# A change to a kernel

A Trainium2 kernel in raw Bass. Each change is traced through the code before it is run; then its result is given, and at the end why.

## The inputs

From the reference program:

~~~python
D_MODEL = 1024
BATCH = 1
SEQ = 256
DEPTH = 2
DEC_BATCH = 1
DEC_SEQ = 256
PAST_LEN = 128
N_EVEN = (DEPTH + 1) // 2
N_ODD = DEPTH // 2
EPS = 1e-6
SSD_HEADS = 16
SSD_HEAD_DIM = 64
SSD_INNER = SSD_HEADS * SSD_HEAD_DIM
SSD_GROUPS = 2
SSD_HPG = SSD_HEADS // SSD_GROUPS
SSD_STATE = 128
SSD_CONV = 3
SSD_CHUNK = 128
SSD_CONV_DIM = SSD_INNER + 2 * SSD_GROUPS * SSD_STATE
MLA_HEADS = 8
MLA_Q_LORA = 256
MLA_KV_LORA = 128
MLA_NOPE = 128
MLA_ROPE = 64
MLA_V = 128
MLA_QBLOCK = 128
ROPE_THETA = 10000.0
EVEN_IN = SSD_INNER + SSD_CONV_DIM + 2 * SSD_HEADS + MLA_Q_LORA + MLA_KV_LORA + MLA_ROPE
EVEN_MIX = SSD_INNER + MLA_HEADS * MLA_V
GLA_HEADS = 4
GLA_KEY = D_MODEL // 2
GLA_VAL = D_MODEL
GLA_HK = GLA_KEY // GLA_HEADS
GLA_HV = GLA_VAL // GLA_HEADS
GLA_GATE_RANK = 16
GLA_GATE_NORM = 16.0
GLA_CHUNK = 64
ODD_IN = 2 * GLA_KEY + 2 * GLA_VAL + 2 * GLA_GATE_RANK
D_FF = 2816
FFN_CONV = 3
kernel_name = 'hybrid_ssd_mla_gla_encoder'
~~~

The reference program's inputs, by name, type and shape:

~~~text
x_prompt: float32 [1, 256, 1024]
x_sample: float32 [1, 256, 1024]
hyb_w_in: float32 [1, 1024, 3040]
ssd_conv_w: float32 [1, 3, 1536]
ssd_conv_b: float32 [1, 1536]
ssd_a_log: float32 [1, 2, 16]
ssd_dt_bias: float32 [1, 2, 16]
ssd_d: float32 [1, 16]
ssd_norm_w: float32 [1, 1024]
mla_q_norm_w: float32 [1, 256]
mla_w_qb: float32 [1, 256, 1536]
mla_kv_norm_w: float32 [1, 128]
mla_w_kvb: float32 [1, 128, 2048]
hyb_w_out: float32 [1, 2048, 1024]
gla_w_in: float32 [1, 1024, 3104]
gla_w_gk2: float32 [1, 2, 16, 512]
gla_b_gk: float32 [1, 2, 512]
gla_norm_w: float32 [1, 256]
gla_w_out: float32 [1, 1024, 1024]
ffn_w_in: float32 [2, 1024, 5632]
ffn_conv_w: float32 [2, 3, 5632]
ffn_conv_b: float32 [2, 5632]
ffn_w_out: float32 [2, 2816, 1024]
norm_w: float32 [2, 4, 1024]
~~~

## The kernel

This version passes the check below. Parts that the changes do not touch are left out, as marked.

~~~python
# ... lines 1 to 3 stand in the diff
from concourse import mybir
F32, F32R = mybir.dt.float32, mybir.dt.float32r
ACT, ALU, AX = mybir.ActivationFunctionType, mybir.AluOpType, mybir.AxisListType
P = 128
D = 1024
KD = D // P
SEQ, NREQ = 256, 2
T = SEQ * NREQ
NBLK = T // P
# ... lines 13 to 15 left out
QLORA, NOPE, ROPE, MHEADS = 256, 128, 64, 8
QSCALE = float(NOPE + ROPE) ** -0.5
GLA_HEADS, CH = 4, 64
# ... lines 19 to 24 stand in the diff
          ("gin", 25, (KD,)), ("gout", 8, (KD,)), ("fin1", 2 * FF, (KD,)), ("fout1", 24, FOUT_PARTS)]
BASE, BLOCKS, _at = {}, [], 0
for _n, _c, _k in STREAM:
    BASE[_n] = _at
# ... lines 29 to 36 left out
    slot, after, loads, split_at = [], [], [], {}
# ... lines 38 to 52 left out
SLOT, AFTER, LOADS, SPLIT_AT = _slots()
# ... lines 54 to 57 left out
PAIRS = KD // 2
TURN = {0: 2, 1: 3, 2: 2, 3: 4}
GROUPED = {2: 4}
# ... lines 61 to 67 stand in the diff
CCOLS = {"ident": 0, "never": 128, "seldup": 384, "selrot": 512}
NCONST = 640
NEVER = -2.0 ** 30
def build_program(nc, x_in, w_stream, w_gk, params, consts, rope, glac, out):
    ctx = ExitStack()
    with ctx:
        sems = {}
        def sem(name):
            if name not in sems:
                sems[name] = ctx.enter_context(nc.semaphore(name))
            return sems[name]
        def sb(name, cols, dtype=F32, stack=ctx, parts=P):
            return stack.enter_context(nc.sbuf_tensor(name, [parts, cols], dtype))
        xres = sb("xres", KD * T)
        raw, wlo, whi = [], [], []
# ... lines 83 to 91 left out
        ubuf = [sb(f"ubuf{i}", T) for i in range(2)]
        with ExitStack() as s:
            xtok_late = sb("xtok1", NBLK * T, F32, s)
# ... lines 95 to 100 stand in the diff
        ones = sb("ones", SEQ)
        small = sb("small", 16)
        with ExitStack() as s:
            xw_hi = sb("xw_hi", KD * T, F32R, s)
            xw_lo = sb("xw_lo", KD * T, F32R, s)
# ... lines 106 to 109 left out
        with ExitStack() as s:
            sb("to_xw_chunk_4", 4 * T, F32, s)
            gsq = [sb(f"gsq{i}", T, F32, s) for i in range(4)]
            sb("to_att", 4 * T, F32, s)
            att = [sb(f"att{i}", NREQ * 2 * SEQ, F32, s) for i in range(2)]
        sb("xw_region", 2 * KD * T)
        with ExitStack() as s:
# ... lines 117 to 120 left out
            cosin = sb("cosin", 2 * T, F32, s)
            cst = sb("cst", NCONST - P, F32, s)
# ... lines 123 to 163 left out
            for i in range(SLOTS, MORE_SLOTS):
                slot(i, s)
# ... lines 166 to 171 stand in the diff
                with ExitStack() as q2:
                    wgk = sb("wgk", 2 * 4 * P, F32, q2)
                    lr = sb("lr", T, F32, q2)
                vtok = sb("vtok", NBLK * D, F32, q)
                lr_r = sb("lr_r", T, F32R, q)
                gl = sb("gl", 2 * GLA_HEADS * T, F32, q)
# ... lines 178 to 180 left out
                with ExitStack() as q2:
                    qx = [sb(f"qx{i}", NREQ * P, F32, q2) for i in range(2)]
                    sb("to_vtok", 4 * P, F32, q2)
                wgk_r = sb("wgk_r", 2 * 4 * P, F32R, q)
# ... lines 185 to 193 stand in the diff
        def ck(t, c, n=1):
            return t[:, bass.ds(c * T, n * T)]
        def ckr(t, c, r, n=1):
            return t[:].rearrange("p (c r s) -> p c r s", r=NREQ, s=SEQ)[:, c:c + n, r]
        def of_request(t, r, n=SEQ):
            return t[:, r * n:(r + 1) * n]
        def prm(name, c=0):
            return par[:, bass.ds(PCOLS[name] + c, 1)]
        def con(name, n=P):
            return cst[:, CCOLS[name] - P:CCOLS[name] - P + n]
        def req(ap):
            return ap.rearrange("p (r s) -> p r s", r=NREQ)
# ... lines 206 to 221 left out
        w_hi, w_lo, mm = sem("w_hi"), sem("w_lo"), sem("mm_block")
        def turns(eng, t0, t1, body):
            for t in range(t0, t1):
                body(t, t)
# ... lines 226 to 230 left out
                sp.wait_ge(sem("gla_s"), 2 * GLA_HEADS)
# ... lines 232 to 244 left out
        def his(act, at):
            for f in SPLIT_AT.get(at, ()):
                hi(act, f)
# ... lines 248 to 468 left out
        def dve_res(dve, k, m_tile):
# ... lines 470 to 490 left out
            def add(r, i):
# ... lines 492 to 512 left out
        def dve_res_low(dve, k, r, c):
            dve.wait_ge(sem("res_hi"), of("res_hi", k) + r * KD + c + 1)
            nc.vector.scalar_tensor_tensor(out=ckr(xw_lo, c, r)[:, 0], in0=ckr(xres, c, r)[:, 0],
# ... lines 516 to 522 stand in the diff
            nc.vector.tensor_tensor(wgk_r[low, :], wgk[low, :], wgk_r[low, :].bitcast(F32), ALU.subtract).then_inc(
                sem("gate_w"), 1)
        def dve_res_rstd(dve, k, sqx):
            for r in range(NREQ):
                dve.wait_ge(sem("res_sq"), of("res_sq", k) + (r + 1) * PAIRS)
                nc.vector.tensor_reduce(of_request(sqacc, r),
                                        sqx[:].rearrange("p (c r s) -> p r s c", c=KD, r=NREQ)[:, r], AX.X,
                                        ALU.add).then_inc(sem("res_red"), 1)
            dve.wait_ge(sem("res_sd"), of("res_sd", k) + 1)
            nc.vector.reciprocal(small[:, 12:16], small[:, 12:16]).then_inc(sem("res_rs"), 1)
# ... lines 533 to 535 left out
        def act_start(act):
            hi(act, 0)
            act.wait_ge(sem("par_in"), 16)
            for r in range(NREQ):
                for c in range(KD):
                    if c % 2 == 0:
                        act.wait_ge(sem(f"x_in{r * PAIRS + c // 2}"), 16)
                    nc.scalar.activation(ckr(xw_hi, c, r)[:, 0], ckr(xres, c, r)[:, 0], ACT.Copy,
                                         scale=prm("norm", x_norm(-1) + c)).then_inc(sem("res_hi"), 1)
# ... lines 545 to 640 left out
        def pe_hin(pe):
            base = BASE["hin"]
            pe_start(pe, [hbank(j) for j in range(3)])
            def block(j):
                if j == 22:
                    pe.wait_ge(sem("cb_set"), NBLK)
                elif j == 23:
                    pe.wait_ge(sem("hin_u"), 22)
                elif 5 <= j <= 20:
                    pe.wait_ge(sem("hin_u"), j - 2)
                product(pe, base + j, hbank(j)[:], xw_hi, xw_lo,
                        beside={1: lambda: pe_res_sums(pe, -1), 6: lambda: pe_res_spread(pe, -1)} if j == 3 else None)
# ... lines 653 to 659 stand in the diff
            for j in range(2 * SIDE, 24):
                block(j)
                if 0 <= j - TURN0 < NBLK:
# ... lines 663 to 669 left out
        def act_hin(act):
            base = BASE["hin"]
            def conv(t, ft):
                for u in range(2):
# ... lines 674 to 677 left out
                    nc.scalar.activation(cbuf[u][:], ubuf[u][:], ACT.Identity, bias=prm("cb", c),
                                         scale=prm("cw", 12 + c)).then_inc(sem("hin_mid"), 1)
# ... lines 680 to 726 left out
        def dve_hin(dve):
# ... lines 728 to 733 left out
            def first(u):
                dve.wait_ge(mm, base + 2 * CONV0 + u + 1)
                scaled(dve, ubuf[u][:], hbank(2 * CONV0 + u)).then_inc(sem("hin_u"), 1)
            dve_dt(dve, first)
            def conv(t, ft):
                for u in range(2):
                    c = 2 * t + u - 4
                    if c >= 2:
                        dve.wait_ge(mm, base + 2 * t + u + 1)
                        dve.wait_ge(sem("hin_taps"), 2 * c - 2)
                        scaled(dve, ubuf[u][:], hbank(2 * t + u)).then_inc(sem("hin_u"), 1)
                for u in range(2):
                    c = 2 * t + u - 4
                    dve_taps(dve, ubuf[u], cbuf[u], "cw", 12, c, "hin_mid", "hin_taps", c)
# ... lines 748 to 754 stand in the diff
                dve.wait_ge(mm, base + j + 1)
# ... lines 756 to 759 left out
                scaled(dve, ubuf[u][:], hbank(j)).then_inc(sem("hin_u"), 1)
# ... lines 761 to 782 left out
        def act_dt(act):
            act.wait_ge(sem("hin_u"), 1)
            nc.scalar.activation(cbuf[2][0:64, :], mq[0:64, 0:T], ACT.Abs,
                                 bias=prm("dtb")[0:64]).then_inc(sem("dt_act"), 1)
# ... lines 787 to 855 left out
        def dve_dt_by_token(dve):
            dve.wait_ge(sem("dt_T"), 1)
# ... lines 858 to 864 stand in the diff
            nc.scalar.activation(never_r[:], con("never", 2 * P), ACT.Copy).then_inc(sem("picks"), 1)
# ... lines 866 to 1101 left out
        def act_mla_deviation(act):
            act.wait_ge(sem("dt_dve"), 12)
            for i, n in enumerate((P, QLORA)):
                act.wait_ge(sem("mla_ss"), i + 1)
                nc.scalar.activation(cbuf[2 + i][:], bank[6 + i][:], ACT.Sqrt, bias=prm("eps"),
                                     scale=1.0 / n).then_inc(sem("mla_sd"), 1)
# ... lines 1108 to 1121 left out
        def act_mla_prep(act):
            act.wait_ge(sem("mla_n"), 3)
            act.wait_ge(sem("ssd_y"), 8)
            for i in range(2):
                nc.scalar.activation(ck(qn_hi, i), ck(mq, 2 + i), ACT.Copy, scale=prm("qn", i)).then_inc(
                    sem("mla_hi"), 1)
            act.wait_ge(sem("ssd_y"), 12)
            nc.scalar.activation(ckv_hi[:], ck(mq, 1), ACT.Copy, scale=prm("kvn")).then_inc(sem("mla_hi"), 1)
        def dve_mla_low(dve):
            for i, (dst, src, w) in enumerate(((ck(qn_lo, 0), ck(qn_hi, 0), prm("qn", 0)),
# ... lines 1132 to 1134 left out
                nc.vector.scalar_tensor_tensor(out=dst, in0=ck(mq, 1 + (i + 1) % 3), scalar=w, in1=src.bitcast(F32),
                                               op0=ALU.mult, op1=ALU.subtract).then_inc(sem("mla_lo"), 1)
        def pe_mla_prep(pe):
            pe.wait_ge(sem("ssd_both"), HEADS - 1)
# ... lines 1139 to 1145 stand in the diff
                                        ALU.mult).then_inc(sem("mla_kd"), 1)
        def dve_mla_prep(dve):
            dve.wait_ge(sem("mla_kd"), 2)
            dve.wait_ge(sem("ssd_y"), 16)
            nc.vector.tensor_tensor(kre[:], kr_part[0][:], kr_part[1][:], ALU.add).then_inc(sem("mla_kd"), 1)
# ... lines 1151 to 1160 left out
        def pe_mla(pe):
# ... lines 1162 to 1164 left out
            def queries(i, u):
# ... lines 1166 to 1246 left out
            def values(n, frees=False):
                i, u = n // 2, n % 2
                pe.wait_ge(sem("mla_act"), made(i, 4))
                if n >= 2:
                    pe.wait_ge(sem("mla_olo"), n - 1)
                for r in range(NREQ):
                    pe.wait_ge(sem("mla_pT_dve" if r else "mla_pT_act"), n + 1)
                    for kb in range(2):
                        at = (2 * r + kb) * 2 * P + u * P
                        last = nc.tensor.matmul(bank[6 + u][:, r * SEQ:(r + 1) * SEQ], vp[i % 2][:, at:at + P],
                                                probT[:, r * T + kb * SEQ:r * T + (kb + 1) * SEQ],
                                                start=kb == 0, stop=kb == 1)
                        if frees and r == 0 and kb == 0:
                            last.then_inc(mm, 1)
                last.then_inc(sem("mla_o"), 1)
# ... lines 1262 to 1317 left out
            def outs(n):
                act.wait_ge(sem("mla_o"), n + 1)
                nc.scalar.activation(ck(co_hi, n), bank[6 + n % 2][:], ACT.Copy).then_inc(sem("mla_ohi"), 1)
# ... lines 1321 to 1355 left out
        def dve_mla(dve):
# ... lines 1357 to 1387 left out
            def outs(n):
                dve.wait_ge(sem("mla_ohi"), n + 1)
                nc.vector.tensor_tensor(ck(co_lo, n), bank[6 + n % 2][:], ck(co_hi, n).bitcast(F32),
                                        ALU.subtract).then_inc(sem("mla_olo"), 1)
# ... lines 1392 to 1415 left out
            turned(MHEADS - 1)
            outs(MHEADS - 1)
# ... lines 1418 to 1431 stand in the diff
            def gate(t):
                if t:
                    pe.wait_ge(sem("gate_min"), t)
                else:
                    pe.wait_ge(sem("gate_w"), 2)
# ... lines 1437 to 1467 stand in the diff
                if t:
                    his(act, base + 2 * t + 1)
                act.wait_ge(sem("gate_mm"), t + 1)
                if ft:
                    act.wait_ge(sem("gate_act"), 3 * t)
                nc.scalar.activation(cbuf[0][:], bank[4][:], ACT.Abs, bias=prm("bgk", t)).then_inc(sem("gate_act"), 1)
                act.wait_ge(sem("gate_act"), 3 * t + 1)
                nc.scalar.activation(cbuf[0][:], cbuf[0][:], ACT.Exp, scale=-1.0).then_inc(sem("gate_act"), 1)
                act.wait_ge(sem("gate_act"), 3 * t + 2)
                if ft:
# ... lines 1478 to 1499 stand in the diff
            return gl[:, t * T:(t + 1) * T].rearrange("p (c x) -> p c x", x=CH)
        def dve_from_middle(dve, t):
            d = t // GLA_HEADS
            at, last = slice(t * NREQ * NCH, (t + 1) * NREQ * NCH), 0 if d else CH - 1
            dve.wait_ge(sem("gate_scan"), t + 1)
            nc.vector.tensor_copy(ends[:, at].unsqueeze(2), chunks_of(t)[:, :, last:last + 1]).then_inc(
                sem("gate_ends"), 1)
            dve.wait_ge(sem("gate_ends"), t + 1)
            early = chunks_of(t)[:, d::2]
            nc.vector.tensor_tensor(early, early, ends[:, at][:, d::2].unsqueeze(2).broadcast_to([P, NREQ * NCH // 2, CH]),
                                    ALU.subtract).then_inc(sem("gate_mid"), 1)
        def dve_carries(dve):
            dve.wait_ge(sem("gate_ends"), G0)
            by_chunk = ends[:].rearrange("p (i c) -> p i c", c=NCH)
            nc.vector.tensor_tensor(carry[:].unsqueeze(2), by_chunk[:, :, 1:2], by_chunk[:, :, 2:3], ALU.add).then_inc(
# ... lines 1515 to 1533 stand in the diff
                        sem("gate_sub"), 1)
                    dve.wait_ge(sem("gate_sub"), t + 1)
                    nc.vector.tensor_tensor_scan(out=way(d, gl[:, bass.ds(t * T, T)]),
                                                 data0=way(d, gmask[:, d:d + T]), data1=way(d, ubuf[0][:]),
                                                 initial=0.0, op0=ALU.mult, op1=ALU.add).then_inc(
                                                     sem("gate_scan"), 1)
                return body
            dve.wait_ge(mm, base + 1)
            scaled(dve, lr[:], gbank(0)).then_inc(sem("gin_u"), 1)
            dve.wait_ge(sem("gin_u"), 1)
            nc.vector.tensor_copy(lr_r[:], lr[:]).then_inc(sem("gate_lr"), 1)
            dve.wait_ge(sem("gate_lr"), 1)
# ... lines 1546 to 1593 stand in the diff
            if n == 0:
# ... lines 1595 to 1607 stand in the diff
            return bank[5 if hd == 3 else 4]
        def sbank(d, r):
            return bank[2 * (1 - d) + r]
        def pe_gla(pe):
            def scores(n):
                hd, d = n // 2, n % 2
                pe.wait_ge(sem("gla_kk"), n + 1)
# ... lines 1615 to 1639 stand in the diff
                    for r in range(NREQ):
                        for s in range(2):
                            at = (2 * r + s) * D + hd * 2 * P + w * P
                            last = nc.tensor.matmul(bank[5 + w][:, r * SEQ:(r + 1) * SEQ], vtok[:, at:at + P],
                                                    att[hd % 2][:, (2 * r + s) * SEQ:(2 * r + s + 1) * SEQ],
                                                    start=s == 0, stop=s == 1)
                    last.then_inc(sem("gla_o"), 1)
# ... lines 1647 to 1654 left out
                last.then_inc(sem("gla_ss"), 1)
# ... lines 1656 to 1660 left out
            def outs(hd):
                base = BASE["gout"]
                for c in range(GROUPED[2]):
                    if hd == 0:
                        pe.wait_ge(w_lo, base + c + 1)
                    for k in (2 * hd, 2 * hd + 1):
                        if c == 0:
                            pe.wait_ge(sem("gla_lo"), k + 1)
                        first, last = three(base + c, bank[c][:], ck(xw_hi, k), ck(xw_lo, k), k, k == 0, k == KD - 1)
                    if hd == GLA_HEADS - 1:
                        last.then_inc(mm, 1)
# ... lines 1672 to 1690 left out
            outs(1)
            spread(3)
            outs(2)
# ... lines 1694 to 1707 stand in the diff
                    nc.scalar.activation(ck(gqkv, 8 + 2 * hd + w), bank[5 + w][:], ACT.Copy).then_inc(
                        sem("gla_om"), 1)
                    if hd >= 2:
                        act.wait_ge(sem("gla_ss"), hd - 1)
                    nc.scalar.activation(gsq[2 * (hd % 2) + w][:], bank[5 + w][:], ACT.Square).then_inc(
                        sem("gla_osq"), 1)
            def deviation(hd):
                act.wait_ge(sem("gla_ss"), hd + 1)
                at = slice(hd * NBLK, (hd + 1) * NBLK)
                nc.scalar.activation(gsum[:, at], bank[7][:, at], ACT.Sqrt, bias=prm("eps"),
                                     scale=1.0 / (2 * P)).then_inc(sem("gla_sd"), 1)
            def high(hd):
# ... lines 1720 to 1735 stand in the diff
            cross_scores(2, 1)
            cross_scores(3, 0)
            outs(2)
            deviation(1)
            cross_scores(3, 1)
            act.wait_ge(sem("gla_s"), 8)
# ... lines 1742 to 1751 left out
        def dve_gla(dve):
            dve.wait_ge(mm, BASE["gin"] + 25)
            def gated(hd):
                dve.wait_ge(sem("gla_spread"), hd + 1)
                for w in range(2):
# ... lines 1757 to 1759 left out
                    nc.vector.scalar_tensor_tensor(out=ubuf[w][:], in0=ck(gqkv, 8 + c), scalar=prm("glan", w),
                                                   in1=rstd_bank(hd)[:], op0=ALU.mult, op1=ALU.mult).then_inc(
                                                       sem("gla_fin"), 1)
                    dve.wait_ge(sem("gla_fin"), 2 * c + 1)
                    nc.vector.tensor_tensor(ck(gg, c), ck(gg, c), ubuf[w][:], ALU.mult).then_inc(sem("gla_fin"), 1)
            def blocks(ap):
                return ap.rearrange("p (b x) -> p b x", x=P)[:, 0::3]
            def own_scores(hd, d):
# ... lines 1768 to 1784 stand in the diff
                nc.vector.reciprocal(gsum[:, at], gsum[:, at]).then_inc(sem("gla_rs"), 1)
            def low(hd):
                if hd == 1:
                    dve.wait_ge(sem("gla_lo"), 2)
                dve.wait_ge(sem("gla_o"), 2 * hd + 2)
                for c in (2 * hd, 2 * hd + 1):
                    dve.wait_ge(sem("gla_hi"), c + 1)
                    nc.vector.tensor_tensor(ck(xw_lo, c), ck(gg, c), ck(xw_hi, c).bitcast(F32),
# ... lines 1793 to 1806 stand in the diff
            own_scores(3, 1)
# ... lines 1808 to 1817 left out
        def pool_gla(pool):
            def squares(hd):
# ... lines 1820 to 1827 stand in the diff
            squares(1)
            squares(2)
            pool.wait_ge(sem("gla_s"), 8)
# ... lines 1831 to 1838 left out
        block = ctx.enter_context(nc.Block())
        @block.sync
        def _(sp):
# ... lines 1842 to 1849 left out
            sp.dma_start(ident[:], consts[:, 0:P]).then_inc(sem("ident_in"), 16)
            for f in range(3, TOTAL):
# ... lines 1852 to 1857 left out
                load(sp, f)
            for r in range(NREQ):
                for i in range(PAIRS):
                    if r == NREQ - 1 and i == PAIRS - 1:
# ... lines 1862 to 1875 stand in the diff
            act_out(act, 0, m_hyb)
# ... lines 1877 to 1884 left out
            act_fin(act, 1)
# ... lines 1886 to 1893 stand in the diff
            pool_hin(pool)
# ... lines 1895 to 1904 left out
            m, x = (ckr(t, KD - 2, 1, 2) for t in (m_ffn, xres))
# ... lines 1906 to 1913 stand in the diff
            nc.vector.memset(ones[:], 1.0).then_inc(sem("ones_set"), 1)
# ... lines 1915 to 1949 left out
def _tiles(w, cols):
    kt = w.shape[0] // P
    return w[:, cols].reshape(kt, P, -1, P).transpose(2, 1, 0, 3)
def _by_chunk(v):
    return v.reshape(-1, P).T
def _layout(i):
    a = np.arange
    f32 = np.float32
    sample = {}
# ... lines 1959 to 1966 left out
    queries, keys = [], []
    for h in range(0, MHEADS, 2):
        q_at, kv_at = h * (NOPE + ROPE), h * 2 * P
        nope = [q_at + a(P), q_at + NOPE + ROPE + a(P)]
        rope = np.concatenate([q_at + NOPE + a(ROPE), q_at + 2 * NOPE + ROPE + a(ROPE)])
        queries.append(np.concatenate([_tiles(qb, c)[0] for c in (*nope, rope)], 1))
        keys.append(np.concatenate([kvb[:, kv_at + o:kv_at + o + P].reshape(P, 1, P) for o in (0, 2 * P, P, 3 * P)], 1))
    sample["mla"] = np.concatenate([np.stack(queries), np.stack(keys)], 2)
    sample["hout"] = _tiles(i["hyb_w_out"][0], a(D)).reshape(KD, P, 2, KD, P).transpose(0, 2, 1, 3, 4)
    for l in range(2):
        inner = np.stack([a(FF * P).reshape(FF, P), FF * P + a(FF * P).reshape(FF, P)], 1).reshape(-1)
        sample[f"fin{l}"] = _tiles(i["ffn_w_in"][l], inner)
# ... lines 1979 to 1985 stand in the diff
    wgk = np.zeros((P, 2, 4 * P), f32)
    for d in range(2):
        for part in range(3):
# ... lines 1989 to 1991 left out
    def put(name, v, rows=slice(None)):
        par[rows, PCOLS[name]:PCOLS[name] + v.shape[1]] = v
# ... lines 1994 to 2004 left out
    put("bgk", _by_chunk(i["gla_b_gk"][0]))
    put("glan", _by_chunk(i["gla_norm_w"][0]))
    for l in range(2):
# ... lines 2008 to 2013 stand in the diff
    f32 = np.float32
    n = np.arange(P)
    eye = np.eye(P, dtype=f32)
    up = (n[None, :] >= n[:, None]).astype(f32)
    never = f32(NEVER) * np.concatenate([1 - up.T, 1 - up], 1)
    half = n % ROPE
# ... lines 2020 to 2024 left out
    cst = np.concatenate([eye, never, dup, selrot], 1)
    inv = (f32(1.0) / (f32(10000.0) ** (np.arange(0, ROPE, 2, dtype=f32) / f32(ROPE)))).astype(f32)
    ang = np.arange(SEQ, dtype=f32)[:, None] * inv[None, :]
# ... lines 2028 to 2035 stand in the diff
    nc = bacc.Bacc("TRN2", target_bir_lowering=False, num_devices=1)
    data = _layout({k: np.asarray(v) for k, v in inputs.items()})
    cst, rope, glac = _constants()
# ... lines 2039 to 2049 left out
~~~

## The check

Each version is built for the chip and then run in the instruction-level simulator with its race detector on. The run must end, and the outputs must be finite and agree with the reference within bounds. A version can fail by a data race, a semaphore race, a deadlock, NaN or inf, wrong values, a read of memory that it has not written, or a refusal by the build. The simulator fills memory that was never written with NaN and refuses most reads of bytes that still belong to an earlier tile. The race detector takes semaphore waits and drains, with what follows from them, as order. Queue order serves between TensorE's matmuls and transposes, except in the row-tile case below; on another engine it does not order a compute instruction's write after an earlier compute instruction's read, whatever the distance. It also counts as data races, when nothing orders them, two engines on one PSUM bank and 32-partition quadrant, reads included; two matmuls from different row tiles of one tiling mode into one bank and quadrant; and two Pool instructions in which different Q7 cores both read or both write the same 16 partitions, the cores being counted from each operand's start partition. A wait on an engine's compute instruction covers its earlier compute instructions. Most reads of SBUF or PSUM bytes last written under another tensor's name are refused, padding included.

## Change 1, to the kernel above

~~~diff
--- before.py
+++ after.py
@@ -1,3 +1,4 @@
+import math
 from contextlib import ExitStack
 import concourse.bass as bass
 import numpy as np
@@ -19,6 +20,7 @@
 NCH = SEQ // CH
 GK_NORM = 1.0 / 16.0
 QG = float(P) ** -0.5
+AHEAD = 6
 FF = 2816 // P
 FOUT_PARTS = (8, 7, 7)
 STREAM = [("hin", 24, (KD,)), ("mla", 8, (6, 4)), ("hout", 16, (KD,)), ("fin0", 2 * FF, (KD,)), ("fout0", 24, FOUT_PARTS),
@@ -61,7 +63,7 @@
 PCOLS = {}
 _at = 0
 for _n, _c in [("norm", 64), ("cw", 36), ("cb", 12), ("dtb", 1), ("alog", 1), ("dskip", 8), ("ssdn", 8), ("qn", 2),
-               ("kvn", 1), ("bgk", 8), ("glan", 2), ("fw0", 132), ("fw1", 132), ("fb0", 44), ("fb1", 44), ("eps", 1)]:
+               ("kvn", 1), ("bgk", 8), ("glan", 2), ("fw0", 132), ("fw1", 132), ("fb0", 44), ("fb1", 44), ("eps", 1), ("lnqg", 1)]:
     PCOLS[_n] = _at
     _at += _c
 NPARAM = _at
@@ -95,6 +97,9 @@
         with ExitStack() as s:
             vp1 = sb("vp1", NBLK * 2 * P, F32, s)
             prob1 = sb("prob1", 4 * SEQ, F32, s)
+        with ExitStack() as s:
+            sb("to_cbuf2", 2 * T, F32, s)
+            qx4, qx5 = (sb(f"qx{i}", NREQ * P, F32, s) for i in (4, 5))
         cbuf = [sb(f"cbuf{i}", T) for i in range(4)]
         par = sb("par", NPARAM)
         ident = sb("ident", P)
@@ -166,6 +171,9 @@
         with ExitStack() as s:
             sqx_ffn = sb("sqx_ffn", KD * T, F32, s)
         with ExitStack() as s:
+            with ExitStack() as q:
+                sb("to_gqkv_chunk_12", 12 * T, F32, q)
+                qt4, ek4, qt5, ek5 = (sb(name, T, F32, q) for name in ("qt4", "ek4", "qt5", "ek5"))
             gqkv = sb("gqkv", 16 * T, F32, s)
             gg = sb("gg", 8 * T, F32, s)
             with ExitStack() as q:
@@ -185,9 +193,10 @@
                 with ExitStack() as q2:
                     qx += [sb(f"qx{i}", NREQ * P, F32, q2) for i in (2, 3)]
                 gmask = sb("gmask", T + CH, F32, q)
-                tri = sb("tri", 3 * P, F32, q)
-                ek = [sb(f"ek{i}", T, F32, q) for i in range(4)]
-                qt = [sb(f"qt{i}", T, F32, q) for i in range(4)]
+                tri = sb("tri", 2 * P, F32, q)
+                ek = [sb(f"ek{i}", T, F32, q) for i in range(4)] + [ek4, ek5]
+                qt = [sb(f"qt{i}", T, F32, q) for i in range(4)] + [qt4, qt5]
+                qx += [qx4, qx5]
             with ExitStack() as q:
                 m_gla = sb("m_gla", KD * T, F32, q)
         bank = [ctx.enter_context(nc.psum_tensor(f"bank{i}", [P, T], F32)) for i in range(8)]
@@ -516,7 +525,7 @@
                                            scalar=prm("norm", x_norm(k) + c), in1=ckr(xw_hi, c, r)[:, 0].bitcast(F32),
                                            op0=ALU.mult, op1=ALU.subtract).then_inc(sem("res_lo"), 1)
         def dve_gate_weights(dve):
-            dve.wait_ge(sem("wgk_in"), 16)
+            dve.wait_ge(sem("gla_in"), 48)
             nc.vector.tensor_copy(wgk_r[:], wgk[:]).then_inc(sem("gate_w"), 1)
             dve.wait_ge(sem("gate_w"), 1)
             low = slice(64, 96)
@@ -653,7 +662,7 @@
             for j in range(3, 2 * SIDE):
                 if j == 4:
                     pe.wait_ge(sem("ident_in"), 16)
-                    pe.wait_ge(sem("cst_in"), 16)
+                    pe.wait_ge(sem("cst_in"), 32)
                 block(j)
             pe_dt_turn(pe)
             pe_mla_squares(pe)
@@ -748,7 +757,7 @@
             turns(dve, CONV0, SIDE, conv)
             dve_dt_by_token(dve)
             turns(dve, SIDE, Z0, conv)
-            dve.wait_ge(sem("cst_in"), 16)
+            dve.wait_ge(sem("cst_in"), 32)
             dve.wait_ge(sem("ident_in"), 16)
             for j in range(2 * Z0, 24):
                 u = j % 2
@@ -858,7 +867,7 @@
             nc.vector.tensor_copy(cols[:], bank[2][:]).then_inc(sem("dt_dve"), 1)
         def act_picks(act):
             act.wait_ge(sem("ident_in"), 16)
-            act.wait_ge(sem("cst_in"), 16)
+            act.wait_ge(sem("cst_in"), 32)
             for h in (slice(0, 64), slice(64, 128)):
                 nc.scalar.activation(ident_r[h, :], ident[h, h], ACT.Copy).then_inc(sem("picks"), 1)
             nc.scalar.activation(eye_r[:], ident[:], ACT.Copy).then_inc(sem("picks"), 1)
@@ -1139,7 +1148,6 @@
             nc.tensor.matmul(bank[2][:], con("seldup"), ck(mq, 0), start=True, stop=True)
             nc.tensor.matmul(bank[3][:], con("selrot"), ck(mq, 0), start=True, stop=True).then_inc(sem("mla_kr"), 1)
         def dve_mla_rotated(dve):
-            dve.wait_ge(sem("rope_in"), 16)
             dve.wait_ge(sem("mla_kr"), 1)
             for i in range(2):
                 nc.vector.tensor_tensor(kr_part[i][:], bank[2 + i][:], cosin[:, i * T:(i + 1) * T],
@@ -1418,14 +1426,22 @@
         def pool_mla(pool):
             for i in range(8):
                 los(pool, BASE["mla"] + i)
-        G0 = 8
+        G0, V0 = 8, 9
+        def gin_evicted(j):
+            return j + 1 if j < V0 else j + 1 - KD
+        def value_bank(g, b):
+            return bank[(0, 1, 2, 3)[b] if g else (2, 3, 5, 6)[b]]
         def gbank(j):
             return bank[(2, 3, 5)[j] if j < 3 else (0, 1, 5, 6)[(j - 3) % 4]]
         def pe_gin(pe):
             base = BASE["gin"]
             pe_group(pe, 1, "gin", [gbank(j) for j in range(3)])
             def block(j):
-                if j >= 5:
+                if j >= V0 + KD + 4:
+                    pe.wait_ge(sem("gin_u"), gin_evicted(j - 4))
+                elif j >= V0 + KD:
+                    pe.wait_ge(sem("vtok_dve" if (j - V0) % 2 else "vtok_act"), (j - V0 - KD) // 2 + 2)
+                elif j >= 5:
                     pe.wait_ge(sem("gin_u"), {5: 3, 6: 1}.get(j, j - 3))
                 product(pe, base + j, gbank(j)[:], xw_hi, xw_lo,
                         beside={6: lambda: pe_res_sums(pe, 1), 8: lambda: pe_res_spread(pe, 1)} if j == 3 else None)
@@ -1437,31 +1453,41 @@
                     pe.wait_ge(sem("gate_lr"), 2)
                 nc.tensor.matmul(bank[4][:], wgk_r[:, t * P:(t + 1) * P], lr_r[:], start=True, stop=True).then_inc(
                     sem("gate_mm"), 1)
-            for j in range(3, 1 + 2 * G0):
-                block(j)
+            def values(g, i):
+                f = base + V0 + 4 * g + i
+                s = SLOT[f]
+                pe.wait_ge(w_lo, f + 1)
+                for b in range(NBLK):
+                    if i == 0 and g == 0 and b >= 2:
+                        pe.wait_ge(sem("gin_u"), 4 + b)
+                    elif i == 0 and g and b < 2:
+                        pe.wait_ge(sem("gin_u"), 8 + b)
+                    elif i == 0 and g:
+                        pe.wait_ge(sem("vtok_dve" if b % 2 else "vtok_act"), 1)
+                    for k in range(2):
+                        xh, xl = (ck(t, 2 * i + k)[:, b * P:(b + 1) * P] for t in (xw_hi, xw_lo))
+                        wh, wl = (ck(t, k) for t in (whi[s], wlo[s]))
+                        o = value_bank(g, b)[:]
+                        nc.tensor.matmul(o, xh, wh, start=i == 0 and k == 0, stop=False)
+                        nc.tensor.matmul(o, xh, wl, start=False, stop=False)
+                        last = nc.tensor.matmul(o, xl, wh, start=False, stop=i == 3 and k == 1)
+                last.then_inc(mm, 1)
+            for j in range(3, V0 + KD):
+                if j < V0:
+                    block(j)
+                else:
+                    values((j - V0) // 4, (j - V0) % 4)
                 if 4 <= j <= 6:
                     gate(j - 4)
                 elif j >= 7 and j % 2:
                     gate((j - 1) // 2)
-            for t in range(G0, 12):
-                block(1 + 2 * t)
-                blk = t - G0
-                if blk:
-                    pe.wait_ge(sem("vtok_act"), blk)
-                    pe.wait_ge(sem("vtok_dve"), blk)
-                else:
-                    pe.wait_ge(sem("gin_u"), 17)
-                for half in range(2):
-                    for c in range(4):
-                        last = nc.tensor.transpose(bank[2 + half][:, c * P:(c + 1) * P],
-                                                   ck(gqkv, 8 + half * 4 + c)[:, blk * P:(blk + 1) * P], ident[:])
-                    last.then_inc(sem("v_T"), 1)
-                block(2 + 2 * t)
+            for j in range(V0 + KD, 25):
+                block(j)
         def act_gla_loads(act):
             act.wait_ge(sem("out_m"), of("out_m", 2))
-            act.dma_start(wgk[:], w_gk).then_inc(sem("wgk_in"), 16)
-            act.dma_start(gmask[:], glac[:, 0:T + CH]).then_inc(sem("gmask_in"), 16)
-            act.dma_start(tri[:], glac[:, T + CH:T + CH + 3 * P]).then_inc(sem("tri_in"), 16)
+            act.dma_start(wgk[:], w_gk).then_inc(sem("gla_in"), 16)
+            act.dma_start(gmask[:], glac[:, 0:T + CH]).then_inc(sem("gla_in"), 16)
+            act.dma_start(tri[:], glac[:, T + CH:T + CH + 2 * P]).then_inc(sem("gla_in"), 16)
         def act_gin(act):
             base = BASE["gin"]
             def body(t, ft):
@@ -1478,22 +1504,30 @@
                     act.wait_ge(sem("gate_sub"), t)
                 nc.scalar.activation(cbuf[1][:], cbuf[0][:], ACT.Ln, bias=ones[:, 0:1]).then_inc(sem("gate_act"), 1)
                 his(act, base + 2 * t + 2)
-            turns(act, 0, G0, body)
+            def values(g):
+                act.wait_ge(mm, base + V0 + 4 * g + 4)
+                for b in (0, 2):
+                    nc.scalar.activation(vtok[:, b * D + g * T:b * D + (g + 1) * T], value_bank(g, b)[:], ACT.Copy,
+                                         scale=small[:, 12 + b:13 + b]).then_inc(sem("vtok_act"), 1)
+            turns(act, 0, 6, body)
+            values(0)
+            turns(act, 6, G0, body)
+            values(1)
             act.wait_ge(sem("carry_set"), 1)
             nc.scalar.activation(carry[:], carry[:], ACT.Exp, scale=GK_NORM).then_inc(sem("carry_exp"), 1)
             act.wait_ge(sem("gate_mid"), G0)
             for n in range(4):
                 act_gate_exps(act, n)
+            his(act, base + 1 + 2 * G0)
+            for n in range(4, AHEAD):
+                act_gate_exps(act, n)
             for t in range(G0, 12):
                 for u in range(2):
                     j = 1 + 2 * t + u
-                    his(act, base + j)
-                    act.wait_ge(sem("gin_u"), j + 1)
+                    if j > 1 + 2 * G0:
+                        his(act, base + j)
+                    act.wait_ge(sem("gin_u"), gin_evicted(j))
                     nc.scalar.activation(ck(gg, j - 17), ubuf[u][:], ACT.Silu).then_inc(sem("gin_silu"), 1)
-                    if u == 0:
-                        act.wait_ge(sem("v_T"), 2 * (t - G0) + 1)
-                        nc.scalar.activation(vtok[:, (t - G0) * D:(t - G0) * D + T], bank[2][:], ACT.Copy).then_inc(
-                            sem("vtok_act"), 1)
         def way(d, ap):
             return ap[:, ::-1] if d else ap
         def chunks_of(t):
@@ -1515,19 +1549,28 @@
                 sem("carry_set"), 1)
         def dve_gin(dve):
             base = BASE["gin"]
+            def values(g):
+                dve.wait_ge(mm, base + V0 + 4 * g + 4)
+                for b in (1, 3):
+                    nc.vector.tensor_scalar(vtok[:, b * D + g * T:b * D + (g + 1) * T], value_bank(g, b)[:],
+                                            small[:, 12 + b:13 + b], None, ALU.mult).then_inc(sem("vtok_dve"), 1)
             def part(d):
+                def least(t, ft):
+                    if ft:
+                        dve.wait_ge(sem("gate_scan"), t)
+                    dve.wait_ge(sem("gate_act"), 3 * t + 1)
+                    nc.vector.tensor_scalar(ubuf[0][:], bank[4][:], prm("bgk", t), 0.0, ALU.add,
+                                            ALU.min).then_inc(sem("gate_min"), 1)
                 def body(t, ft):
-                    for u in range(2):
+                    for u in range(2 if t < GLA_HEADS else 0):
                         dve.wait_ge(mm, base + 2 * t + u + 2)
                         scaled(dve, ck(gqkv, 2 * t + u), gbank(1 + 2 * t + u)).then_inc(sem("gin_u"), 1)
-                        if u == 0 and t:
-                            dve_from_middle(dve, t - 1)
                         if u == (t < 3):
-                            if ft:
-                                dve.wait_ge(sem("gate_scan"), t)
-                            dve.wait_ge(sem("gate_act"), 3 * t + 1)
-                            nc.vector.tensor_scalar(ubuf[0][:], bank[4][:], prm("bgk", t), 0.0, ALU.add,
-                                                    ALU.min).then_inc(sem("gate_min"), 1)
+                            least(t, ft)
+                    if t >= GLA_HEADS:
+                        least(t, ft)
+                    if ft:
+                        dve_from_middle(dve, t - 1)
                     dve.wait_ge(sem("gate_act"), 3 * t + 3)
                     dve.wait_ge(sem("gate_min"), t + 1)
                     nc.vector.tensor_tensor(ubuf[0][:], ubuf[0][:], cbuf[1][:], ALU.subtract).then_inc(
@@ -1546,48 +1589,38 @@
             low = slice(32, 64)
             nc.vector.tensor_tensor(lr_r[low, :], lr[low, :], lr_r[low, :].bitcast(F32), ALU.subtract).then_inc(
                 sem("gate_lr"), 1)
-            dve.wait_ge(sem("gmask_in"), 16)
-            dve.wait_ge(sem("tri_in"), 16)
             part(0)(0, 0)
             turns(dve, 1, 4, part(0))
-            turns(dve, 4, G0 - 1, part(1))
-            part(1)(G0 - 1, G0 - 1)
+            turns(dve, 4, 6, part(1))
+            values(0)
+            turns(dve, 6, G0, part(1))
             dve_from_middle(dve, G0 - 1)
             dve_carries(dve)
+            values(1)
             for t in range(G0, 12):
                 for u in range(2):
                     dve.wait_ge(mm, base + 2 * t + u + 2)
                     if t > G0:
                         dve.wait_ge(sem("gin_silu"), 2 * (t - G0) + u - 1)
                     scaled(dve, ubuf[u][:], gbank(1 + 2 * t + u)).then_inc(sem("gin_u"), 1)
-                    if u == 0:
-                        dve.wait_ge(sem("v_T"), 2 * (t - G0) + 2)
-                        nc.vector.tensor_copy(vtok[:, (t - G0) * D + T:(t - G0 + 1) * D], bank[3][:]).then_inc(
-                            sem("vtok_dve"), 1)
-                        if t == 11:
-                            dve_keys(dve, 2)
-                if t == G0 + 1:
-                    for n in range(2):
+                if t > G0:
+                    for n in (2 * (t - G0) - 2, 2 * (t - G0) - 1):
                         dve_keys(dve, n)
         def pool_gin(pool):
             for at in range(BASE["gin"] + 1, BASE["gin"] + 25):
                 los(pool, at)
-                if at == BASE["gin"] + 21:
-                    pool_queries(pool, 0)
-                    pool_queries(pool, 1)
-                if at == BASE["gin"] + 23:
-                    pool_queries(pool, 2)
-                    pool_queries(pool, 3)
+                if at >= BASE["gin"] + 19:
+                    pool_queries(pool, at - BASE["gin"] - 19)
         def act_gate_exps(act, n):
             hd, d = n // 2, n % 2
-            if n >= 4:
-                act.wait_ge(sem("gla_s"), n - 3)
+            if n >= AHEAD:
+                act.wait_ge(sem("gla_s"), n - AHEAD + 1)
             f = slice((d * GLA_HEADS + hd) * T, (d * GLA_HEADS + hd + 1) * T)
-            nc.scalar.activation(qt[n % 4][:], gl[:, f], ACT.Exp, scale=GK_NORM).then_inc(sem("gla_e"), 1)
-            nc.scalar.activation(ek[n % 4][:], gl[:, f], ACT.Exp, scale=-GK_NORM).then_inc(sem("gla_e"), 1)
+            nc.scalar.activation(qt[n % AHEAD][:], gl[:, f], ACT.Exp, bias=prm("lnqg"), scale=GK_NORM).then_inc(sem("gla_e"), 1)
+            nc.scalar.activation(ek[n % AHEAD][:], gl[:, f], ACT.Exp, scale=-GK_NORM).then_inc(sem("gla_e"), 1)
         def dve_keys(dve, n):
             dve.wait_ge(sem("gla_e"), 2 * n + 2)
-            nc.vector.tensor_tensor(ek[n % 4][:], ck(gqkv, 4 + n // 2), ek[n % 4][:], ALU.mult).then_inc(
+            nc.vector.tensor_tensor(ek[n % AHEAD][:], ck(gqkv, 4 + n // 2), ek[n % AHEAD][:], ALU.mult).then_inc(
                 sem("gla_kk"), 1)
         def pool_queries(pool, n):
             hd, d = n // 2, n % 2
@@ -1595,13 +1628,13 @@
                 pool.wait_ge(sem("carry_exp"), 1)
                 pool.wait_ge(sem("gate_mm"), G0)
             pool.wait_ge(sem("gla_e"), 2 * n + 1)
-            nc.gpsimd.tensor_tensor(qt[n % 4][:], ck(gqkv, hd), qt[n % 4][:], ALU.mult).then_inc(sem("gla_q"), 1)
+            nc.gpsimd.tensor_tensor(qt[n % AHEAD][:], ck(gqkv, hd), qt[n % AHEAD][:], ALU.mult).then_inc(sem("gla_q"), 1)
             pool.wait_ge(sem("gla_q"), 2 * n + 1)
-            if n >= 4:
-                pool.wait_ge(sem("gla_s"), n - 3)
+            if n >= AHEAD:
+                pool.wait_ge(sem("gla_s"), n - AHEAD + 1)
             at = (d * GLA_HEADS + hd) * NREQ
-            nc.gpsimd.tensor_tensor(req(qx[n % 4][:]),
-                                    req(qt[n % 4][:])[:, :, P * (1 - d):P * (2 - d)],
+            nc.gpsimd.tensor_tensor(req(qx[n % AHEAD][:]),
+                                    req(qt[n % AHEAD][:])[:, :, P * (1 - d):P * (2 - d)],
                                     carry[:, at:at + NREQ].unsqueeze(2).broadcast_to([P, NREQ, P]),
                                     ALU.mult).then_inc(sem("gla_q"), 1)
         def rstd_bank(hd):
@@ -1615,25 +1648,26 @@
                 pe.wait_ge(sem("gla_q"), 2 * n + 2)
                 if hd:
                     pe.wait_ge(sem("gla_att_b" if d else "gla_att_f"), 2 * hd)
+                    pe.wait_ge(sem("gla_db" if d else "gla_df"), 2 * hd)
                 elif d == 0:
                     pe.wait_ge(sem("vtok_act"), 4)
                     pe.wait_ge(sem("vtok_dve"), 4)
                 else:
-                    pe.wait_ge(sem("gin_u"), 25)
+                    pe.wait_ge(sem("gin_u"), gin_evicted(24))
                 for r in range(NREQ):
                     out = sbank(d, r)
                     def against(s, queries, to):
                         return nc.tensor.matmul(out[:, s * SEQ + to * P:s * SEQ + (to + 1) * P],
-                                                ek[n % 4][:, r * SEQ + s * P:r * SEQ + (s + 1) * P], queries,
+                                                ek[n % AHEAD][:, r * SEQ + s * P:r * SEQ + (s + 1) * P], queries,
                                                 start=True, stop=True)
                     for s in range(2):
-                        against(s, qt[n % 4][:, r * SEQ + s * P:r * SEQ + (s + 1) * P], s)
-                    last = against(d, of_request(qx[n % 4], r, P), 1 - d)
+                        against(s, qt[n % AHEAD][:, r * SEQ + s * P:r * SEQ + (s + 1) * P], s)
+                    last = against(d, of_request(qx[n % AHEAD], r, P), 1 - d)
                 last.then_inc(sem("gla_s"), 1)
             def values(hd):
                 pe.wait_ge(sem("gla_att_f"), 2 * hd + 2)
                 pe.wait_ge(sem("gla_att_b"), 2 * hd + 2)
-                pe.wait_ge(sem("gla_dg"), hd + 1)
+                pe.wait_ge(sem("gla_db"), 2 * hd + 2)
                 for w in range(2):
                     if hd:
                         pe.wait_ge(sem("gla_osq"), 2 * hd - 1 + w)
@@ -1694,14 +1728,14 @@
             outs(3)
         def act_gla(act):
             def cross_scores(hd, d):
-                act.wait_ge(sem("gla_db" if d else "gla_df"), 2 * hd + 2)
+                act.wait_ge(sem("gla_s"), 2 * hd + d + 1)
                 if hd >= 2:
                     act.wait_ge(sem("gla_o"), 2 * hd - 2)
                 for r in range(NREQ):
                     at = (2 * r + d) * SEQ + (1 - d) * P
                     nc.scalar.activation(att[hd % 2][:, at:at + P],
                                          sbank(d, r)[:, d * SEQ + (1 - d) * P:d * SEQ + (2 - d) * P],
-                                         ACT.Copy, scale=QG).then_inc(sem("gla_att_b" if d else "gla_att_f"), 1)
+                                         ACT.Copy).then_inc(sem("gla_att_b" if d else "gla_att_f"), 1)
             def outs(hd):
                 for w in range(2):
                     act.wait_ge(sem("gla_o"), 2 * hd + w + 1)
@@ -1720,16 +1754,14 @@
                 for c in (2 * hd, 2 * hd + 1):
                     act.wait_ge(sem("gla_fin"), 2 * c + 2)
                     nc.scalar.activation(ck(xw_hi, c), ck(gg, c), ACT.Copy).then_inc(sem("gla_hi"), 1)
+            cross_scores(0, 0)
             nc.scalar.activation(small[:, 5:6], prm("eps"), ACT.Exp)
-            cross_scores(0, 0)
-            act_gate_exps(act, 4)
             cross_scores(0, 1)
-            act_gate_exps(act, 5)
+            act_gate_exps(act, 6)
             cross_scores(1, 0)
-            act_gate_exps(act, 6)
+            act_gate_exps(act, 7)
             outs(0)
             cross_scores(1, 1)
-            act_gate_exps(act, 7)
             cross_scores(2, 0)
             outs(1)
             deviation(0)
@@ -1768,17 +1800,16 @@
                 if hd >= 2 and d == 0:
                     dve.wait_ge(sem("gla_o"), 2 * hd - 2)
                 dve.wait_ge(sem("gla_s"), 2 * hd + d + 1)
-                mask = tri[:, d * P:(d + 1) * P].bitcast(mybir.dt.uint32).unsqueeze(1).broadcast_to([P, 2, P])
+                own = [blocks(of_request(att[hd % 2], r, T)) for r in range(NREQ)]
                 if d:
                     dve.wait_ge(sem("gla_df"), 2 * hd + 2)
-                for r in range(NREQ):
-                    nc.vector.copy_predicated(blocks(of_request(att[hd % 2], r, T)), mask, blocks(sbank(d, r)[:])).then_inc(
-                        sem("gla_db" if d else "gla_df"), 1)
-                if d:
-                    dve.wait_ge(sem("gla_db"), 2 * hd + 2)
-                    own = att[hd % 2][:].rearrange("p (r b x) -> p r b x", r=NREQ, x=P)[:, :, 0::3]
-                    twice = tri[:, 2 * P:3 * P].unsqueeze(1).unsqueeze(1).broadcast_to([P, NREQ, 2, P])
-                    nc.vector.tensor_tensor(own, own, twice, ALU.mult).then_inc(sem("gla_dg"), 1)
+                    mask = tri[:, P:2 * P].bitcast(mybir.dt.uint32).unsqueeze(1).broadcast_to([P, 2, P])
+                    for r in range(NREQ):
+                        nc.vector.copy_predicated(own[r], mask, blocks(sbank(d, r)[:])).then_inc(sem("gla_db"), 1)
+                else:
+                    mask = tri[:, 0:P].unsqueeze(1).broadcast_to([P, 2, P])
+                    for r in range(NREQ):
+                        nc.vector.tensor_tensor(own[r], blocks(sbank(d, r)[:]), mask, ALU.mult).then_inc(sem("gla_df"), 1)
             def reciprocals(hd):
                 at = slice(hd * NBLK, (hd + 1) * NBLK)
                 dve.wait_ge(sem("gla_sd"), hd + 1)
@@ -1793,14 +1824,11 @@
                                             ALU.subtract).then_inc(sem("gla_lo"), 1)
             own_scores(0, 0)
             own_scores(0, 1)
-            dve_keys(dve, 3)
             own_scores(1, 0)
-            dve_keys(dve, 4)
-            dve_keys(dve, 5)
+            dve_keys(dve, 6)
             own_scores(1, 1)
+            dve_keys(dve, 7)
             own_scores(2, 0)
-            dve_keys(dve, 6)
-            dve_keys(dve, 7)
             own_scores(2, 1)
             reciprocals(0)
             own_scores(3, 0)
@@ -1820,8 +1848,6 @@
                 pool.wait_ge(sem("gla_osq"), 2 * hd + 2)
                 s0, s1 = gsq[2 * (hd % 2)], gsq[2 * (hd % 2) + 1]
                 nc.gpsimd.tensor_tensor(s0[:], s0[:], s1[:], ALU.add).then_inc(sem("gla_sq"), 1)
-            for n in (4, 5):
-                pool_queries(pool, n)
             squares(0)
             for n in (6, 7):
                 pool_queries(pool, n)
@@ -1862,14 +1888,13 @@
                         break
                     sp.wait_ge(sem("res_x"), of("res_x", 3) + r * PAIRS + i + 1)
                     sp.dma_start(ckr(out, 2 * i, r, 2), ckr(xres, 2 * i, r, 2)).then_inc(sem("out_stored"), 16)
-            sp.wait_ge(sem("out_stored"), (NREQ * PAIRS - 1) * 16)
-            sp.wait_ge(sem("last_stored"), 16)
+            sp.wait_ge(sem("out_stored"), NREQ * PAIRS * 16)
         @block.scalar
         def _(act):
             act.dma_start(par[:], params).then_inc(sem("par_in"), 16)
             act_start(act)
             act.dma_start(cst[:], consts[:, P:NCONST]).then_inc(sem("cst_in"), 16)
-            act.dma_start(cosin[:], rope).then_inc(sem("rope_in"), 16)
+            act.dma_start(cosin[:], rope).then_inc(sem("cst_in"), 16)
             act_hin(act)
             act_ssd(act)
             act_mla(act)
@@ -1886,8 +1911,8 @@
             act_out(act, 3, m_ffn)
             act.wait_ge(sem("last_sp"), 1)
             nc.scalar.activation(rstd[:, 0:SEQ], bank[5][:, 0:SEQ], ACT.Copy).then_inc(sem("last_rstd"), 1)
-            act.wait_ge(sem("last_x"), 1)
-            act.dma_start(ckr(out, KD - 2, 1, 2), ckr(xres, KD - 2, 1, 2)).then_inc(sem("last_stored"), 16)
+            act.wait_ge(sem("last_x"), 2)
+            act.dma_start(ckr(out, KD - 2, 1, 2), ckr(xres, KD - 2, 1, 2)).then_inc(sem("out_stored"), 16)
         @block.gpsimd
         def _(pool):
             pool_start(pool)
@@ -1906,8 +1931,8 @@
             pool.wait_ge(sem("out_m"), of("out_m", 4))
             pool.wait_ge(sem("last_rstd"), 1)
             nc.gpsimd.tensor_tensor(m, m, rstd[:, 0:SEQ].unsqueeze(1).broadcast_to([P, 2, SEQ]), ALU.mult).then_inc(
-                sem("last_t"), 1)
-            pool.wait_ge(sem("last_t"), 1)
+                sem("last_x"), 1)
+            pool.wait_ge(sem("last_x"), 1)
             nc.gpsimd.tensor_tensor(x, x, m, ALU.add).then_inc(sem("last_x"), 1)
         @block.vector
         def _(dve):
@@ -1979,7 +2004,9 @@
         sample[f"fout{l}"] = _tiles(i["ffn_w_out"][l], a(D))
     lr0 = 3072
     lr = np.tile(lr0 + a(32), 4)
-    sample["gin"] = _tiles(i["gla_w_in"][0], np.concatenate([lr, a(2048), 2048 + a(1024)]))
+    others = _tiles(i["gla_w_in"][0], np.concatenate([lr, a(D), 2 * D + a(D)])).reshape(-1, P, D)
+    values = i["gla_w_in"][0][:, D:2 * D].reshape(KD // 2, 2, P, 2, T).transpose(3, 0, 2, 1, 4).reshape(-1, P, D)
+    sample["gin"] = np.concatenate([others[:9], values, others[9:]])
     sample["gout"] = _tiles(i["gla_w_out"][0], a(D))
     for n, c, k in STREAM:
         sample[n] = np.ascontiguousarray(sample[n]).reshape(c // len(k), P, sum(k) * P)
@@ -2008,6 +2035,7 @@
         put(f"fw{l}", _by_chunk(i["ffn_conv_w"][l]))
         put(f"fb{l}", _by_chunk(i["ffn_conv_b"][l]))
     put("eps", np.full((P, 1), EPS, f32))
+    put("lnqg", np.full((P, 1), math.log(QG), f32))
     sample["par"] = par
     return sample
 def _constants():
@@ -2028,8 +2056,7 @@
     cos, sin = (np.tile(t(ang).T.astype(f32), (2, NREQ)) for t in (np.cos, np.sin))
     table = [np.concatenate(rows) for rows in ((cos, sin), (sin, cos))]
     gmask = np.tile((np.arange(T + CH) % CH != 0).astype(f32), (P, 1))
-    later = up.T < 1
-    return cst, np.concatenate(table, 1), np.concatenate([gmask, later.astype(f32), up.T, f32(QG) * (1 + eye)], 1)
+    return cst, np.concatenate(table, 1), np.concatenate([gmask, up + eye, 1 - up], 1)
 def kernel(**inputs):
     import concourse.bacc as bacc
     from concourse.bass_utils import run_bass_kernel_spmd
~~~

### Trace

1. Hunks in order.
- `import math`; `AHEAD = 6`; parameter `lnqg` = ln(QG).
- `qx4`, `qx5` alias `cbuf[2]`; `qt4, ek4, qt5, ek5` alias `gqkv` chunks 12 to 15; `tri` shrinks to 2P columns; `ek`, `qt`, `qx` have six entries.
- `wgk_in`, `gmask_in`, `tri_in` merge into `gla_in` (wait 48); `rope_in` merges into `cst_in` (waits 32).
- `pe_gin`: blocks 9 to 16 become `values(g, i)`, token-major matmuls into `value_bank` (banks 2,3,5,6, then 0,1,2,3); the transposes go; `gin_evicted` renumbers `gin_u`.
- `act_gin`, `dve_gin`: evict value banks into `vtok`, scaled by `small[:, 12+b]`; exps 4 and 5, keys 2 to 5 and queries 0 to 5 move earlier.
- `act_gate_exps`: index `n % AHEAD`, bias `lnqg`.
- `scores` gains a wait on `gla_db`/`gla_df`; `values` waits on `gla_db`.
- `cross_scores`: the wait on `gla_db`/`gla_df` is replaced by a wait on `gla_s`; `scale=QG` goes.
- `own_scores`: a multiply for d=0, `copy_predicated` for d=1; call orders change.
- Tail semaphores merge (`out_stored`, `last_x`); host layout of `gin` and the masks change.

2. Merged DMA semaphores. Can a wait be met by a partial set? `gla_in` has three DMAs of 16 and the printed wait is 48, the full total. `cst_in` has two DMAs and all three printed waits are 32. The cosin reader `dve_mla_rotated` is covered by the DVE wait of 32 in `dve_hin` if that comes before it; the DVE block's call order is left out. `out_stored`: 7 stores from SP plus 1 from ACT make 8·16 = 128, which equals `NREQ * PAIRS * 16`. `last_x`: both increments are Pool instructions with `wait_ge(last_x, 1)` between them, and ACT waits for 2. Each DMA wait names a total, and Pool raises `last_x` again only behind its wait for 1, so none is ambiguous. The dropped `gmask_in` and `tri_in` waits are covered by the wait of 48 in `dve_gate_weights`, provided it runs before `dve_gin`; `gate(0)` needs `gate_w` 2 and `part(0)(0,0)` depends on `gate(0)`, so it has to precede that body.

3. `gin_u` count. One for `lr`, then t=0..3 give two each: block j brings the count to j+1, up to 9 at j=8. Blocks 17 to 24 add eight, giving 10 to 17. `gin_evicted(17)` = 10 and `gin_evicted(24)` = 17 agree.

4. Banks of group g=0. `gbank(1)` = bank 3, `gbank(0)` = bank 2, `gbank(5)` = bank 5, `gbank(6)` = bank 6. For b=2 the wait is `gin_u` 6 (block 5 evicted); for b=3 it is 7 (block 6 evicted). Banks 2 and 3 held blocks 0 and 1; `block(8)` has already waited for `gin_u` 5. The banks that `pe_res_sums` and `pe_res_spread` use are left out.

5. Banks of group g=1. `gbank(7)` = bank 0 and `gbank(8)` = bank 1, waits `gin_u` 8 and 9. Bank 2 waits `vtok_act` 1 (ACT's b=0 read of bank 2), bank 3 waits `vtok_dve` 1 (DVE's b=1 read of bank 3). Is there a cycle? `values(1,0)` is j=13. ACT reaches `values(0)` after bodies 0 to 5, and body 5 needs `gate(5)`, issued at j=11. The `his` calls up to body 5 reach base+12 and split what PE needs at j=12; the call for base+13 is in body 6, after ACT's `values(0)`, which waits `mm` base+13, raised by j=12. No cycle forms. DVE's `values(0)` follows body 5 likewise.

6. Blocks 17 to 24. `gbank(17)` = index 14%4 = 2, bank 5; the wait is `vtok_act` 2, ACT's b=2 read of bank 5. j=18, bank 6, waits `vtok_dve` 2. j=19, bank 0: (19−17)//2+2 = 3, `vtok_act` 3, g=1 b=0 read of bank 0. j=20, bank 1: `vtok_dve` 3. j=21 waits `gin_evicted(17)` = 10, the eviction of bank 5. All five match their readers.

7. Aliases. Chunks 12 to 15 of `gqkv`: `scaled` now writes chunks 0 to 7 only, and `outs` writes `8 + 2*hd + w` under the name `gqkv`, chunks 12 to 15 for hd = 2, 3, after `gla_o` 2hd+w+1. PE's `values(2)` waits `gla_att_b` 6, which follows `gla_s` 6, so scores 4 and 5 have finished with those tiles. With n%6, scores 6 and 7 use entries 0 and 1, guarded by `gla_s` n−5. `qx4`, `qx5` total 2·256 = T columns, exactly `cbuf[2]`; earlier users are far back in the chain, and the printed gate code uses `cbuf[0]`, `cbuf[1]` only.

8. Values. Forward mask `up + eye` is 2 on the diagonal, 1 above it; backward mask `1 - up` selects the strict other triangle. The old code doubled the diagonal through `1 + eye`, so the result is the same. exp(x/16 + ln QG) carries QG into `qt`, and `qx` inherits it, which matches the dropped `scale=QG`. The value layout (g, i, p, k, T) gives block `4g+i` with k-chunks 2i, 2i+1, as `ck(t, 2*i+k)` and `ck(whi[s], k)` read it. The layout of `small[:, 12:16]` by token block is set in lines left out.

9. Score banks in `act_gla` and `dve_gla`. For n=0, `sbank(0, r)` = banks 2 and 3. PE ends `scores(0)` with `last.then_inc(sem("gla_s"), 1)`. DVE: `dve.wait_ge(sem("gla_s"), 2*hd+d+1)` = 1, then `tensor_tensor(own[r], blocks(sbank(d, r)[:]), mask, ...)` reads bank 2, columns 0:128 and 384:512, all 128 partitions. ACT: `act.wait_ge(sem("gla_s"), 2*hd+d+1)` = 1, then the Copy reads bank 2, columns 128:256, all 128 partitions.

10. Does anything order these two reads? The old line `act.wait_ge(sem("gla_db" if d else "gla_df"), 2*hd+2)` put ACT after both DVE reads, and it is removed. `cross_scores(0,0)` is now the first call in `act_gla`, and with hd=0 its only wait is `gla_s` 1. ACT's earlier waits concern `gin_u` 17 at most, a DVE instruction issued before `own_scores(0,0)`. On the DVE side, `own_scores(0,0)` waits only `mm` and `gla_s`; no printed DVE line waits on `gla_att_f`. The new PE waits in `scores` order only the next PE write after both readers.

11. The Trainium skill, "PSUM — Partial Sum Buffer", states that ScalarE and VectorE reading one bank and quadrant together collide even at disjoint columns, and the check counts such reads as a data race. Both engines are released by the same increment, and the pair has no ordering on any schedule. The same pattern repeats for d=1 on banks 0 and 1 and for every head.

12. Weighing. Steps 2 to 8 close on printed waits, apart from a few lines left out. Space grows by one parameter column and shrinks by 512 bytes in `tri`; the new tiles are aliases. The certain fault is the unordered ACT and DVE read of bank 2 after `gla_s` 1. The forecast is a data race, a PSUM bank conflict at the first GLA score eviction.

Verdict before the run: it fails with a data race (chance of passing: 5 in 100).

### Result

The version failed with a data race.

~~~text
PsumBankConflict: PSUM bank conflict (core 0): Activation READ(bank2) and the earlier DVE READ(bank2) both use PSUM bank 2, partitions 0-31, and nothing orders them: the earlier instruction is DVE instruction #573 and engine Activation is only synchronized with DVE instructions through #570.
Prior Instruction I-4372 : DVE TensorTensor wait:S[gla_s]>=1 out=[dt.float32@att0_set:[[1024, 128], [384, 2], [1, 128]]] in=[dt.float32@bank2_set:[[512, 128], [384, 2], [1, 128]], dt.float32@tri_set:[[256, 128], [0, 2], [1, 128]]] op=AluOpType.mult  update:S[gla_df]++1
Current Instruction I-1865 : ACT Activation wait:S[gla_s]>=1 out=[dt.float32@att0_set+128:[[1024, 128], [1, 128]]] in=[dt.float32@bank2_set+128:[[512, 128], [1, 128]], 0, 1, 0] func=ActivationFunctionType.Copy  update:S[gla_att_f]++1
~~~

## Trying a fix

Steps 9 to 11 found this: DVE `I-4372` and ACT `I-1865` both read bank 2 behind `gla_s` 1. The repair must order the two readers, here DVE before ACT; ACT's former wait on both DVE reads fits the new call orders. The printed `values(g)` evictions keep separate banks.

~~~diff
--- before.py
+++ after.py
@@ -1729,5 +1729,5 @@
         def act_gla(act):
             def cross_scores(hd, d):
-                act.wait_ge(sem("gla_s"), 2 * hd + d + 1)
+                act.wait_ge(sem("gla_db" if d else "gla_df"), 2 * hd + 2)
                 if hd >= 2:
                     act.wait_ge(sem("gla_o"), 2 * hd - 2)
~~~

Each direction has its own count, and DVE raises it to `2 * hd + 2` only after both reads, themselves behind `gla_s`. No cycle shows: `own_scores` precedes whatever needs the matching `cross_scores`, and `reciprocals(0)` needs `deviation(0)`, whose earlier cross reads are served by then. The risk left is a fault later in the run, in the aliases `qt4` to `ek5`, `qx4` and `qx5`, the merged tail semaphores or left-out PE lines. Chance of passing: 88 in 100.

The patched version passed the check.

The run confirms that order between the two readers lets the check pass; the patched version was not run on a chip. The patch cures the fault. It gives up the overlap of both engines' reads of one head and direction, and leaves PE's new wait at `2 * hd` implied. Inside ACT's loop over `r`, a wait for `2 * hd + r + 1` would order each bank alone; that was not run.

## Why change 1 failed

The deciding rule is that two engines on one PSUM bank and quadrant need an order, reads included. The check states it, and the Trainium skill, "PSUM — Partial Sum Buffer", agrees: such reads raise `PSUM_COLLISION` and mostly return wrong data. A chip would be harmed whenever the two reads overlap (not run). Before the change, ACT's wait for DVE's completed reads protected these lines.

The trace in hindsight. The forecast was right, and steps 9 to 11 decided it.

Several steps rested on left-out lines:
- Step 2: the DVE call order for `cosin`.
- Step 4: the banks of `pe_res_sums` and `pe_res_spread`.
- Step 5: which loads `his` handles through `SPLIT_AT`.
- Step 7: the earlier users of `cbuf[2]`.
- Step 8: the layout of `small[:, 12:16]`.

The patched version leaves all of these as the change made them, and it passed, so these doubts close for the simulator only. No second fault showed. The restored wait also covers d=1 and the later heads.

To carry over. When a change moves one engine's wait from the semaphore of another engine that uses PSUM to the matmul's own semaphore, check whether any two engines then access the same bank and quadrant unordered, reads against reads included. Disjoint columns do not make that safe.
